# A change to a kernel

A Trainium2 kernel in Tile. Each change is traced through the code before it is run; then its result is given, and at the end why.

## The inputs

From the reference program:

~~~python
D_MODEL = 2048
BATCH = 1
SEQ = 512
DEPTH = 1
DEC_BATCH = 8
DEC_SEQ = 1
PAST_LEN = 2048
PAGE_SIZE = 128
N_META = 16
HEAD_DIM = 64
N_Q_HEADS = 16
N_KV_HEADS = 4
Q_PER_KV = N_Q_HEADS // N_KV_HEADS
ATTN_WIDTH = N_Q_HEADS * HEAD_DIM
KV_WIDTH = N_KV_HEADS * HEAD_DIM
WINDOW = 128
BLOCK = 128
ROPE_THETA = 10000.0
SSM_WIDTH = D_MODEL // 2
SSM_GROUP = 16
N_SSM_GROUPS = SSM_WIDTH // SSM_GROUP
SSM_STATE = 64
EPS = 1e-6
Q_END = ATTN_WIDTH
K_END = Q_END + KV_WIDTH
V_END = K_END + KV_WIDTH
ZA_END = V_END + ATTN_WIDTH
U_END = ZA_END + SSM_WIDTH
ZS_END = U_END + SSM_WIDTH
GA_END = ZS_END + D_MODEL
IN_WIDTH = GA_END + D_MODEL
IN_SPLITS = (Q_END, K_END, V_END, ZA_END, U_END, ZS_END, GA_END)
kernel_name = "hybrid_swa_sink_s5_meta_decode_step"
~~~

The reference program's inputs, by name, type and shape:

~~~text
x_prompt: float32 [1, 512, 2048]
x_sample: float32 [8, 1, 2048]
cache_win_k: float32 [1, 8, 128, 4, 64]
cache_win_v: float32 [1, 8, 128, 4, 64]
cache_meta_k: float32 [1, 8, 16, 4, 64]
cache_meta_v: float32 [1, 8, 16, 4, 64]
state_ssm_re: float32 [1, 8, 64, 64]
state_ssm_im: float32 [1, 8, 64, 64]
meta_tokens: float32 [16, 2048]
norm_gain: float32 [1, 2048]
w_in: float32 [1, 2048, 8704]
q_norm_gain: float32 [1, 64]
k_norm_gain: float32 [1, 64]
sinks: float32 [1, 16]
a_re: float32 [1, 64, 64]
a_im: float32 [1, 64, 64]
log_dt: float32 [1, 64]
b_re: float32 [1, 64, 64, 16]
b_im: float32 [1, 64, 64, 16]
c_re: float32 [1, 64, 16, 64]
c_im: float32 [1, 64, 16, 64]
d_skip: float32 [1, 1024]
w_glu: float32 [1, 1024, 1024]
b_glu: float32 [1, 1024]
w_attn_out: float32 [1, 1024, 2048]
w_ssm_out: float32 [1, 1024, 2048]
w_out: float32 [1, 2048, 2048]
~~~

## The kernel

This version passes the check below. Parts that the changes do not touch are left out, as marked.

~~~python
import math
from contextlib import ExitStack
import numpy as np
import concourse.bass as bass
import concourse.tile as tile
from concourse import mybir
F32 = mybir.dt.float32
F32R = mybir.dt.float32r
I32 = mybir.dt.int32
AF = mybir.ActivationFunctionType
ALU = mybir.AluOpType
AX = mybir.AxisListType
# ... lines 13 to 16 left out
CH = 268
# ... lines 18 to 76 left out
    def tile(self, shape, dt, name=None):
        n = int(np.prod(shape[1:]))
        if name not in self.at:
            spot = self.spots.get(name)
            if spot:
                base, o = spot
                if base not in self.at:
                    self.at[base] = self.take(self.spots[base, "size"])
                self.at[name] = self.at[base][:, o:]
            else:
                self.at[name] = self.take(n)
        t = self.at[name][:, 0:n]
        return shaped(t if dt == F32 else t.bitcast(dt), shape[1:])
# ... lines 90 to 111 left out
def ssm_prep(nc, K, tmp, psum, dram, R, ident, a_prm, later):
# ... lines 113 to 199 left out
    def powers(tab, z, cnt, tag):
# ... lines 201 to 203 left out
        for i in range(3):
            nz = tmp.tile([P, 2, 32], F32, name=f"{tag}z{i}")
            cmul(v, tmp, nz, zs[-1], zs[-1][:, 0], zs[-1][:, 1], (32,), "c32_")
            zs.append(nz)
# ... lines 208 to 269 left out
def ssm_consts(nc, pool, dram, R, D, ub, a_bT, a_bN, a_cT, e32, d_skip, later, free):
# ... lines 271 to 287 left out
    def times(dst, src, x):
        nc.scalar.activation(out=dst, in_=src, func=AF.Copy, scale=x)
# ... lines 290 to 303 left out
    while not free():
# ... lines 305 to 311 left out
    r1 = pool.tile([P, 2, 512], F32, name="rt1", bufs=1)
    r2 = pool.tile([P, 2, 512], F32, name="rt2", bufs=1)
    v.tensor_tensor(out=r1, in0=B, in1=bc(f4[:, 0], 1, 2), op=ALU.mult)
    v.tensor_tensor(out=r2, in0=B, in1=bc(f4[:, 1], 1, 2), op=ALU.mult)
    v.tensor_tensor(out=B[:, 0], in0=r1[:, 0], in1=r2[:, 1], op=ALU.subtract)
    v.tensor_tensor(out=B[:, 1], in0=r1[:, 1], in1=r2[:, 0], op=ALU.add)
# ... lines 318 to 349 left out
    def outer(dst, i, j):
        v.tensor_tensor(out=dst, in0=bc(x[:, i], 3, 6), in1=bc(y[:, j], 2, 11), op=ALU.mult)
# ... lines 352 to 366 left out
def ssm_load(nc, U, uD):
    src = uD.rearrange("(a q) c -> q a c", a=4)
    for r in range(4):
        s, c = divmod(r, 2)
        rows, o = U[32 * r:32 * r + 32], c * CH
        nc.gpsimd.dma_start(out=rows[:, :, 12:8 + NC], in_=src[:, :, o + 8 + 128 * s:o + 136 + 128 * s])
        nc.gpsimd.dma_start(out=rows[:, :, 8:12], in_=src[:, :, o + 4 * s:o + 4 * s + 4])
    for rows, k in ((U[0:32], 0), (U[96:128], 8 + NC)):
        for c in range(2):
            nc.gpsimd.dma_start(out=rows[:, :, k + 4 * c:k + 4 * c + 4], in_=src[:, :, c * CH + 264:c * CH + CH])
def ssm_block(nc, pool, R, D, ub, y_out, later):
    v = nc.vector
    U, T = R["U"][ub % 2], R["T"][ub % 2]
# ... lines 380 to 465 left out
    dst = y_out.rearrange("(a q) c -> q a c", a=4)
    for r in range(4):
        s, c = divmod(r, 2)
        o = 260 * c + 128 * s
        nc.sync.dma_start(out=dst[:, :, o:o + 128], in_=ga[32 * r:32 * r + 32, :, 12:8 + NC])
    for c in range(2):
        nc.sync.dma_start(out=dst[:, :, 260 * c + 256:260 * c + 260], in_=ga[0:32, :, 4 * c:4 * c + 4])
    yield 0.8
NEG = -1.0e30
def rsqrt_dve(nc, pool, out, v_, shape, tag, end="t", iters=3):
    v = nc.vector
    t = pool.tile(shape, F32, name=tag + end)
    oi, vi = out.bitcast(I32), v_.bitcast(I32)
    v.tensor_scalar(out=oi, in0=vi, scalar1=1, scalar2=None, op0=ALU.arith_shift_right)
    v.tensor_scalar(out=oi, in0=oi, scalar1=-1.0, scalar2=1597463007.0, op0=ALU.mult, op1=ALU.add)
    for _ in range(iters):
        v.tensor_tensor(out=t, in0=v_, in1=out, op=ALU.mult)
        v.scalar_tensor_tensor(out=t, in0=t, scalar=-0.5, in1=out, op0=ALU.mult, op1=ALU.mult)
        v.scalar_tensor_tensor(out=out, in0=t, scalar=1.5, in1=out, op0=ALU.add, op1=ALU.mult)
def sample_heads(nc, pool, dram, smc, idn, raw, rk, rq, ps, later):
# ... lines 486 to 489 left out
    for c in range(2):
        cols = slice(4 * c, 4 * c + 4)
        src, swap = (raw[:, k, :, c, 264:268].rearrange("n p j -> p n j") for k in range(2))
        nc.gpsimd.dma_start(out=x[:, :, cols], in_=src)
        for bl in (slice(0, 2), slice(4, 12)):
            nc.gpsimd.dma_start(out=sw[:, bl, cols], in_=swap[:, bl])
        for e in range(2):
            half = slice(64 * e, 64 * e + 64)
            for dst, r, w in ((rb[half, 4:12, cols], rq, 260), (rb[half, 0:2, cols], rk, CH)):
                s = r[e::2, c * w + w - 4:c * w + w]
                nc.gpsimd.dma_start(out=dst, in_=s.unsqueeze(0).to_broadcast([64] + list(s.shape)))
# ... lines 501 to 503 left out
    for dst, bl, n in ((qs, slice(4, 12), 0), (kvs[:, 0:2], slice(0, 2), 2)):
        v.tensor_scalar(out=dst, in0=x[:, bl], scalar1=smc[:, n:n + 1], scalar2=smc[:, 4:5], op0=ALU.mult, op1=ALU.mult)
        v.tensor_scalar(out=sw[:, bl], in0=sw[:, bl], scalar1=smc[:, n + 1:n + 2], scalar2=smc[:, 5:6], op0=ALU.mult,
                        op1=ALU.mult)
        v.tensor_tensor(out=dst, in0=dst, in1=sw[:, bl], op=ALU.add)
        v.tensor_tensor(out=dst, in0=dst, in1=rb[:, bl], op=ALU.mult)
# ... lines 510 to 583 left out
class Attn:
# ... lines 585 to 629 left out
    def keys(self, k_out):
        nc, v = self.nc, self.nc.vector
        rows = [self.load(e, CH, lambda h: self.rk[2 * e + h]) for e in range(2)]
        yield None
        for e in range(2):
            sb = yield from self.rope(rows[e], CH, self.C["kg"], self.C["kgs"])
            nc.sync.dma_start(out=k_out[e], in_=sb)
            for h in range(2):
# ... lines 638 to 645 left out
                for dst, src in zip(tm(KH, own), (*T, M)):
                    nc.scalar.copy(out=dst, in_=src)
                for dst, src, hi in zip(tm(KL, own), (*T, M), tm(KH, own)):
                    v.tensor_tensor(out=dst, in0=src, in1=hi.bitcast(F32), op=ALU.subtract)
# ... lines 650 to 675 left out
    def queries(self, kv):
        nc, v = self.nc, self.nc.vector
        for j in range(2):
            sb = yield from self.rope(self.pre[j], 260, self.C["qg"], self.C["qgs"], True)
            for h in range(2):
                q = self.pool.tile([P, 4, P], F32R, name=f"QT{2 * j + h}", bufs=1)
                hi, lo = (slice(0, 64), slice(64, 128)) if h == 0 else (slice(64, 128), slice(0, 64))
                src = sb[hi]
                qv = q.rearrange("p b x -> p (b x)")
                nc.scalar.copy(out=qv[hi], in_=src)
                v.tensor_tensor(out=qv[lo], in0=src, in1=qv[hi].bitcast(F32), op=ALU.subtract)
# ... lines 687 to 723 left out
    def turn(self, kv, b, Pn, Pm):
# ... lines 725 to 735 left out
        if b:
            pp = pool.tile([P, 4, P], F32, name="pp", bufs=1)
            nc.scalar.copy(out=pp, in_=pt)
            parts.append((self.V[b - 1][:, 64 * kv:64 * kv + 64], pp))
# ... lines 740 to 755 left out
    def blocks(self, kv, last):
        for b in range(4):
# ... lines 758 to 771 left out
            if b == 0:
                while not self.gated(kv):
# ... lines 774 to 789 left out
    def sample(self, oD):
# ... lines 791 to 803 left out
        for e in range(2):
            part = slice(64 * e, 64 * e + 64)
            src = ps[part, 0, 0:128].rearrange("p (c j b e) -> p e b c j", c=2, j=4, e=2)[:, e]
            for c in range(2):
                v.scalar_tensor_tensor(out=self.oT[part, :, c, 256:260], in0=src[:, :, c], scalar=4.0, in1=zs[part, :, c],
# ... lines 809 to 829 left out
class Background:
    def __init__(self, tc, lanes=3):
        self.tc, self.after = tc, ()
        self.lanes = [[] for _ in range(lanes)]
        self.credit, self.fair, self.cap = 0.0, True, 3.0
    def add(self, gen, lane=0):
        self.lanes[lane].append(gen)
    def step(self, budget):
        self.credit = min(self.credit, self.cap) + budget
        ways = list(self.lanes)
        while any(ways) and self.credit > 0:
            for q in ways if self.fair else ways[:1]:
                if not q or self.credit <= 0:
                    continue
                try:
                    with ExitStack() as st:
                        for ins in self.after:
                            st.enter_context(self.tc.issue_after(ins))
                        cost = next(q[0])
                except StopIteration:
                    q.pop(0)
# ... lines 851 to 856 left out
    def drain(self):
        while any(self.lanes):
            self.step(1e6)
        self.credit = 0.0
class Stream:
# ... lines 862 to 879 left out
    def fill(self, n):
        while self.made < min(self.limit, self.i + n):
            self.make(self.made)
            self.made += 1
    def get(self, ahead=None):
        self.fill(1 + (self.ahead if ahead is None else ahead))
        self.i += 1
        return self.parts.pop(self.i - 1)
class Quads:
# ... lines 889 to 896 left out
    def load(self, upto):
        while self.loaded < min(upto, 4 * self.n):
# ... lines 899 to 909 left out
    def make(self, r):
        nc = self.nc
        q, s = divmod(r, 7)
        if self.LOADS[s] is not None:
            self.load(4 * q + self.LOADS[s] + 4)
        if r < 7 and self.fourth:
            s = (0, 1, 2, 5, 3, 4, 6)[s]
        t = self.raw[4 * q + self.SRC[s]]
        pool, bufs = (self.pool, 3) if r % (3 + self.mp) < 3 else (self.more, self.mp)
        hi = pool.tile([P, 8, P], F32R, name="whi", bufs=bufs)
        lo = pool.tile([P, 8, P], F32R, name="wlo", bufs=bufs)
        with self.tc.high_priority(offset=HIGH):
            for oi in self.SUMS[s]:
                if r < 7 and self.fourth and oi == (2, 0):
                    nc.gpsimd.dma_start(out=self.raw[2], in_=self.w[self.first], accum_op=ALU.add)
                    continue
                o, i = (self.raw[4 * q + j] for j in oi)
                nc.vector.tensor_tensor(out=o, in0=o, in1=i, op=ALU.add)
            nc.scalar.copy(out=hi, in_=t)
            nc.vector.tensor_tensor(out=lo, in0=t, in1=hi.bitcast(F32), op=ALU.subtract)
        self.parts[r] = hi, lo
    def upto(self, n):
        while self.made < min(7 * self.n, n):
            self.make(self.made)
            self.made += 1
    def get(self, ahead=3):
        self.upto(self.i + 1 + ahead)
        self.i += 1
        return self.parts.pop(self.i - 1)
def trunk(tc, A, O):
    nc = tc.nc
    v = nc.vector
    PS, DR = bass.MemoryType.PSUM, bass.MemoryType.DRAM
    st = ExitStack()
    ent = st.enter_context
    cst = ent(tc.tile_pool(name="cst", bufs=1))
    wp = ent(tc.tile_pool(name="wp", bufs=2))
    ev = ent(tc.tile_pool(name="ev", bufs=2))
    dram = ent(tc.tile_pool(name="dram", bufs=1, space=DR))
    auxc, mmc = (tc.tile_pool(name=n, bufs=b, space=PS) for n, b in (("auxp", 1), ("mmp", 2)))
    aux, mmp = auxc.__enter__(), mmc.__enter__()
    bg = Background(tc)
    bud, grain = [BUDGET], [4]
    ws = Stream(tc, nc, wp, A["w"])
    def const(name, pool=cst, dt=F32, bufs=None):
        t = pool.tile(list(A[name].shape), dt, name="k_" + name, bufs=bufs)
        nc.sync.dma_start(out=t, in_=A[name])
        return t
    R_ = cst.tile([P, 2, CH], F32, name="R")
    at = att = oT = orp = None
    gD = dram.tile([48, P, 520], F32, name="gD")
    yD = dram.tile([8, P, 520], F32, name="yD")
    warm = cst.tile([P, 1], F32, name="warm")
    nc.gpsimd.memset(warm, 0.0)
    nc.scalar.activation(out=warm, in_=warm, func=AF.Tanh)
    xn = tc.tile_pool(name="xn", bufs=1)
    xp = xn.__enter__()
    xh, xl = (xp.tile([P, 8, 3, CH], F32R, name=n) for n in ("xh", "xl"))
    quarter = {}
    def quarters():
        for t, n in ((xh, "xhq"), (xl, "xlq")):
            quarter[id(t)] = xp.tile([P, 8, CH], F32R, name=n)
    quarters()
    def xk(t, kt, c, w0):
        if (kt % 2, c) == (0, 1):
            return quarter[id(t)][:, kt // 2, w0:CH]
        return t[:, kt // 2, (0, 1 + c)[kt % 2], w0:CH]
    def xkeep(kt, src, c):
        g = gain[:, kt:kt + 1]
        if c is None and kt % 2:
            dst = [(t[:, kt // 2, 1:3] for t in (xh, xl))]
            src = [src]
        else:
            cs = range(2) if c is None else (c,)
            dst = [[xk(t, kt, c, 0) for t in (xh, xl)] for c in cs]
            src = [src[:, c] for c in cs] if len(cs) > 1 else [src]
        dst = [list(d) for d in dst]
        for (h, l), s in zip(dst, src):
            nc.scalar.activation(out=h, in_=s, func=AF.Copy, scale=g)
        yield
# ... lines 990 to 996 stand in the diff
        for h in range(n):
            wh, wl = ws.get()
            for k in range(8):
                kt = 8 * h + k
                first, last = kt == 0, kt == 8 * n - 1
                for (wt, xo, f, l) in ((wh, hi_of, first, False), (wh, lo_of, False, False), (wl, hi_of, False, last)):
                    for c in range(2):
                        m = nc.tensor.matmul(ps[:, c, 0:W], lhsT=wt[:, k], rhs=xo(kt, c), start=f, stop=l)
                if k % grain[0] == grain[0] - 1:
                    bg.last = m.ins
# ... lines 1007 to 1013 stand in the diff
    def mm_x(w0, **kw):
        return mm(2, lambda k, c: xk(xh, k, c, w0), lambda k, c: xk(xl, k, c, w0), w0, **kw)
    def flat(t):
        return t.rearrange("p c w -> p (c w)")
    def halves(t):
        return t.rearrange("p (c w) -> p c w", c=2)
    nx = 0
    def xblock(**kw):
        nonlocal nx
        i, nx = XORDER[nx], nx + 1
        ps = mm_x(8, **kw)
        with tc.high_priority(offset=HIGH):
            evac(i, ps)
    def evac(i, ps, z=None):
        z = z or ev.tile([P, 2, 260], F32, name="z")
        v.tensor_tensor(out=z, in0=ps, in1=R_[:, :, 8:CH], op=ALU.mult)
        if not 16 <= i < 32:
            nc.scalar.activation(out=z, in_=z, func=AF.Tanh, scale=0.5)
        else:
            t = ev.tile([P, 2, 260], F32, name="t")
            nc.scalar.activation(out=t, in_=z, func=AF.Tanh, scale=0.5)
            v.scalar_tensor_tensor(out=z, in0=t, scalar=1.0, in1=z, op0=ALU.add, op1=ALU.mult)
        nc.sync.dma_start(out=gD[i], in_=flat(z))
    with tc.tile_pool(name="xld", bufs=2, side="right") as xld:
        ones = xld.tile([P, P], F32, name="ones", bufs=1)
        v.memset(ones, 1.0)
        wt = aux.tile([P, 512], F32, name="tr")
        for _ in range(NWARM):
            nc.tensor.matmul(wt[:, 0:P], lhsT=ones, rhs=ones, start=True, stop=True)
        acc = xld.tile([P, 2, CH], F32, name="acc", bufs=1)
        def square(kt):
            sq = acc if kt == 0 else xld.tile([P, 2, CH], F32, name="xsq")
            nc.scalar.activation(out=sq, in_=xrs[kt], func=AF.Square)
            if kt:
                v.tensor_tensor(out=acc, in0=acc, in1=sq, op=ALU.add)
        def keep(i, ps):
            t = xld.tile([P, 2, CH], F32, name="xr", bufs=NXR)
            with tc.high_priority(offset=HIGH):
                nc.scalar.copy(out=t[:, :, 0:260], in_=ps)
            early.append((i, t[:, :, 0:260]))
        xrs, early = [], []
        NB0 = 3
        ps3 = [aux.tile([P, 2, 512], F32, name="aux")] + [mmp.tile([P, 2, 512], F32, name="mm") for _ in range(2)]
        gain = cst.tile([P, 16], F32, name="gain")
        pieces = {0: 1, 1: 1, 2: 2, 4: 4, 8: 4, 12: 4}
        for kt in range(16):
            xr = xld.tile([P, 2, CH], F32, name="xr", bufs=NXR)
            xrs.append(xr)
            nc.sync.dma_start(out=xr, in_=A["x"][:, kt])
            if kt == 0:
                nc.sync.dma_start(out=gain, in_=A["gain"])
            if kt % 8 == 0:
                first = ws.made
                w3 = [ws.tiles(first + j) if kt == 0 else ws.tiles(first + j, xld) for j in range(NB0)]
                ws.made = ws.i = first + NB0
            kp = xkeep(kt, xr, None)
            next(kp)
            for j in range(NB0):
                if kt in pieces:
                    ws.piece(first + j, w3[j], slice(kt % 8, kt % 8 + pieces[kt]))
            next(kp)
            for (_, wh, wl), ps in zip(w3, ps3):
                for (wt, xo, f, l) in ((wh, xh, kt == 0, False), (wh, xl, False, False), (wl, xh, False, kt == 15)):
                    for c in range(2):
                        nc.tensor.matmul(ps[:, c, 0:260], lhsT=wt[:, kt % 8], rhs=xk(xo, kt, c, 8), start=f, stop=l)
            if kt > 1:
                square(kt - 2)
        for j in (1, 2, 0):
            keep(j, ps3[j][:, :, 0:260])
        early.sort(key=lambda e: e[0])
        square(14)
        square(15)
        idn = const("idn")
        af = acc.rearrange("p c w -> p (c w)")
        rp = [aux.tile([P, 512], F32, name=n) for n in ("tr", "wg")]
        toks = [(i, 128 * i, min(128, 2 * CH - 128 * i)) for i in range(5)]
        var = xld.tile([P, 5], F32, name="var", bufs=1)
        rt = xld.tile([P, 5], F32, name="rt", bufs=1)
        v.memset(var, 1.0)
        for i, t0, n in toks:
            nc.tensor.matmul(rp[1][0:n, 32 + i:33 + i], lhsT=af[:, t0:t0 + n], rhs=ones[:, 0:1], start=True, stop=True)
        for sl, n in ((slice(0, 4), P), (slice(4, 5), 24)):
            v.tensor_scalar(out=var[0:n, sl], in0=rp[1][0:n, 32 + sl.start:32 + sl.stop], scalar1=1.0 / 2048, scalar2=1e-6,
                            op0=ALU.mult, op1=ALU.add)
        rsqrt_dve(nc, xld, rt, var, [P, 5], "rx")
        Rf = R_.rearrange("p c w -> p (c w)")
        for i, t0, n in toks:
            dg = xld.tile([P, P], F32, name="dg")
            v.tensor_scalar(out=dg[0:n, 0:n], in0=idn[0:n, 0:n], scalar1=rt[0:n, i:i + 1], scalar2=None, op0=ALU.mult)
            nc.tensor.matmul(rp[i // 4][:, t0 % 512:t0 % 512 + n], lhsT=ones[0:n], rhs=dg[0:n, 0:n], start=True, stop=True)
        v.tensor_copy(out=Rf[:, 0:512], in_=rp[0])
        v.tensor_copy(out=Rf[:, 512:536], in_=rp[1][:, 0:24])
        for i in range(NB0, NB0 + 2):
            keep(i, mm_x(8))
        for i, t in early:
            evac(XORDER[i], t)
        nx = NB0 + 2
    C = {"idn": idn}
    e32, dsk, bglu, smc = const("e32"), const("dsk"), const("bglu"), const("smc")
    sp, Ds = None, {}
    ready, done, uDs = -1, 0, {}
    def ssm_sets():
        nonlocal ready
        for ub in range(8):
            Ds[ub] = {}
            yield from ssm_consts(nc, sp, dram, S, Ds[ub], ub, A["bT"], A["bN"], A["cT"], e32, dsk,
                                  lambda: tc.issue_after(bg.last), lambda: ub - 2 not in Ds)
            ready = ub
    def load_u():
        for ub in sorted(uDs):
            if ub < done + 2:
                ssm_load(nc, S["U"][ub % 2], uDs.pop(ub))
    def ssm(ub):
        nonlocal done
        while ready < ub:
            yield None
        yield from ssm_block(nc, sp, S, Ds[ub], ub, yD[ub], lambda: tc.issue_after(bg.last))
        del Ds[ub]
        done = ub + 1
        load_u()
    rawD = dram.tile([12, 2, P, 2, CH], F32, name="rawD")
    skD, rkD = (dram.tile([4, 2 * CH], F32, name=n) for n in ("skD", "rkD"))
    sqD, rqD = (dram.tile([16, 520], F32, name=n) for n in ("sqD", "rqD"))
    C["sel"] = const("sel")
    sqs = []
    def heads(i):
        W = CH if i < 4 else 260
        ps = mm_x(CH - W)
        sb = ev.tile([P, 2, W], F32, name="z")
        with tc.high_priority(offset=HIGH):
            v.tensor_tensor(out=sb, in0=ps, in1=R_[:, :, CH - W:], op=ALU.mult)
        nc.sync.dma_start(out=rawD[i][0][:, :, CH - W:], in_=sb)
        if i in (2, 3):
            nc.sync.dma_start(out=O["v"][i - 2], in_=sb)
            return
        for q in range(4):
            b = 32 * (q ^ 1)
            nc.sync.dma_start(out=rawD[i][1][b:b + 32, :, CH - W:], in_=sb[32 * q:32 * q + 32])
        sq = ev.tile([P, 2, W], F32, name="t")
        nc.scalar.activation(out=sq, in_=sb, func=AF.Square)
        sqs.append(sq)
        def sums():
            if "ax" not in S:
                S["ax"] = aux.tile([P, 2, 512], F32, name="aux")
            ps = S["ax"][:, 1, P:]
            for c in range(2):
                for j in range(2):
                    o = 64 * j + 32 * c
                    nc.tensor.matmul(ps[o:o + 32, 0:W], lhsT=C["sel"], rhs=sqs[j][:, c], start=True, stop=True)
            sqs.clear()
            ss = ev.tile([P, W], F32, name="z")
            nc.scalar.copy(out=ss, in_=ps[:, 0:W])
            dst = skD if i < 4 else sqD[2 * (i - 5):2 * (i - 5) + 4]
            dst = dst.rearrange("(j h) (c w) -> j c h w", j=2, c=2)
            for j in range(2):
                nc.sync.dma_start(out=dst[j], in_=ss[64 * j:64 * j + 64:16])
# ... lines 1170 to 1183 stand in the diff
                                     lambda: tc.issue_after(bg.last))
        smp.extend(qk)
        smp.extend((yield from sample_weigh(nc, smpl, dram, *qk, A["ssk"], A["kc"], A["vc"], lambda: tc.issue_after(bg.last))))
    def product(bank, W, x, first, ps=range(8)):
        for p in ps:
            for (wt, e, f, l) in ((W[0], 0, True, False), (W[0], 1, False, False), (W[1], 0, False, True)):
                m = nc.tensor.matmul(bank, lhsT=wt[:, p], rhs=x(p, e), start=first and f and p == 0,
                                     stop=l and p == 7, skip_group_check=not first and len(ps) == 8)
        bg.last = m.ins
    def quad(qs, x, banks, y, done, late=False, step=lambda: None, last=None):
        a, b, c, d = banks
        first = ((b, 0), (d, 6), (c, 3), (b, 4))
        kept = (y[0][:, 0], 1.0), (y[1][:, 0], 1.0), (y[1][:, 1], -1.0)
        def keep3(n):
            with tc.high_priority(offset=HIGH):
                nc.scalar.activation(out=kept[n][0], in_=first[n][0], func=AF.Copy, scale=kept[n][1])
        W = [qs.get() for n in range(4)] if late else []
        early = [(first[n][0], W[n], x[first[n][1]]) for n in range(3)] + [(a, W[3], x[1])] if late else []
        for p in early:
            product(*p, True, range(7))
        for n, p in enumerate(early):
            product(*p, False, range(7, 8))
            if n < 3:
                keep3(n)
        for n, (bank, k) in enumerate(first):
            if late and n < 3:
                continue
            product(bank, qs.get(), x[k], n < 3)
            if n in (0, 2):
                keep3(n)
                if n:
                    keep3(1)
            step()
        product(c, qs.get(), x[2], False)
        with tc.high_priority(offset=HIGH):
            nc.scalar.copy(out=y[0][:, 1], in_=c)
            v.tensor_tensor(out=y[0][:, 1], in0=y[0][:, 1], in1=b, op=ALU.add)
        step()
        if not late:
            product(a, qs.get(), x[1], True)
        with tc.high_priority(offset=HIGH):
            v.tensor_tensor(out=y[0][:, 0], in0=y[0][:, 0], in1=a, op=ALU.add)
            done(0)
        step()
        if last:
            last[0]()
        product(b, qs.get(), x[5], False)
        with tc.high_priority(offset=HIGH):
            if last:
                last[1](b)
            else:
                v.tensor_tensor(out=y[1], in0=y[1], in1=bc(b, 1, 2), op=ALU.subtract)
                done(1)
        step()
    tauc = tc.tile_pool(name="tau", bufs=1, side="right")
    tau = tauc.__enter__()
    tbc = tc.tile_pool(name="tb", bufs=1, side="right")
    tb = tbc.__enter__()
    tt = [tau.tile([P, 2, 4, 260], F32R, name=f"tau{p}") for p in range(8)]
    def taus():
        xgs = []
        def load(p):
            if p < 8:
                xgs.append(tb.tile([P, 2, 2, CH], F32, name="xg", bufs=4))
                with tc.issue_after(bg.last):
                    nc.sync.dma_start(out=xgs[p], in_=A["x"][:, 2 * p:2 * p + 2])
        for p in range(3):
            load(p)
        yield 0.0
        for p in range(8):
            load(p + 3)
            xg = xgs[p]
            for k in range(2):
                nc.scalar.activation(out=xg[:, k], in_=xg[:, k], func=AF.Copy, scale=gain[:, 2 * p + k:2 * p + k + 1])
            T = tb.tile([P, 4, 260], F32, name="T", bufs=2)
            b = xg.rearrange("p k c w -> p (k c) w")[:, :, 8:CH]
            v.tensor_tensor(out=T[:, 0:3:2], in0=b[:, 0:4:3], in1=bc(b[:, 1], 1, 2), op=ALU.subtract)
            v.scalar_tensor_tensor(out=T[:, 1], in0=T[:, 0], scalar=-1.0, in1=b[:, 3], op0=ALU.mult, op1=ALU.subtract)
            v.tensor_tensor(out=T[:, 3], in0=T[:, 1], in1=b[:, 2], op=ALU.add)
            nc.scalar.copy(out=tt[p][:, 0], in_=T)
            yield 1.6
            v.tensor_tensor(out=tt[p][:, 1], in0=T, in1=tt[p][:, 0].bitcast(F32), op=ALU.subtract)
            yield 1.2
    bg.add(taus())
    qs = Quads(tc, nc, A["w"], ws.i + 2 * NA, NQ, wp, 3, 2)
    ws.limit = qs.first
    for i in range(NA):
        if i == NA - 1:
            bg.drain()
            tbc.__exit__(None, None, None)
            qrc = tc.tile_pool(name="qr", bufs=1, side="right")
            qs.more = qrc.__enter__()
            qs.load(3)
            xblock(after=lambda h: qs.upto(1 + h))
        else:
            xblock()
    mmc.__exit__(None, None, None)
    prc = tc.tile_pool(name="prf", bufs=1, space=PS)
    prp = prc.__enter__()
    def xpart(k, c):
        return lambda p, e: xk((xh, xl)[e], 2 * p + k, c, 8)
    xs = [xpart(0, 0), xpart(1, 0), xpart(1, 1)] + [lambda p, e, n=n: tt[p][:, e, n] for n in range(4)]
    S = {}
    flats = [xp.tile([P, 8 * CH], F32, name="work", tag=n) for n in ("xhq", "xlq")]
    bg.add(ssm_prep(nc, kept(flats[0][:, 0:NKEPT]), Places([flats[1], flats[0][:, NKEPT:]], spots()), aux, dram, S, C["idn"],
                    A["prm"], lambda: tc.issue_after(bg.last)))
    kD = dram.tile([P, NKEPT], F32, name="kept")
    def again():
        nc.gpsimd.dma_start(out=kD, in_=flats[0][:, 0:NKEPT])
        quarters()
        raw = [qs.more.tile([P, 8, P], F32, name="raw", bufs=3).rearrange("p k n -> p (k n)") for _ in range(3)]
        raw = [raw[n // 3][:, CH * (n % 3):CH * (n % 3) + CH] for n in range(8)]
        for n, r in enumerate(raw):
            nc.sync.dma_start(out=r, in_=A["x"][:, 2 * n, 1])
        yield 0.0
        yield None
        for n, r in enumerate(raw):
            list(xkeep(2 * n, r, 1))
            yield 0.5
    for q in range(NQ):
        if q == NQ - 1:
            bg.drain()
        y = [ev.tile([P, 2, 260], F32, name="zt"[q % 2]) for n in range(2)]
        banks = {k: prp.tile([P, 512], F32, name=f"pr{(q + n) % 4}")[:, 0:260] for n, k in enumerate("bdca")}
        if q == 0:
            banks["b"] = aux.tile([P, 2, 512], F32, name="aux")[:, 0, 0:260]
        i0, nx, nst = nx, nx + 2, 0
        def step():
            nonlocal nst
            nst += 1
            if (q, nst) == (NQ - 1, 3):
                bg.add(again())
            bg.step(GBUDGET if q < NQ - 1 else 1.2)
            if q == NQ - 1:
                if nst == 1:
                    ws.i = ws.made = qs.first + 4 * NQ
                    ws.limit = NUNIT
                if nst > 4:
                    ws.fill(nst - 4)
        quad(qs, xs, [banks[k] for k in "abcd"], y, lambda n: evac(XORDER[i0 + n], y[n], y[n]), step=step)
    prc.__exit__(None, None, None)
    mmc = tc.tile_pool(name="mmp", bufs=2, space=PS)
    mmp = mmc.__enter__()
    qrc.__exit__(None, None, None)
    tauc.__exit__(None, None, None)
    bg.drain()
    smplc = tc.tile_pool(name="smpl", bufs=2)
    smpl = smplc.__enter__()
    scst = tc.tile_pool(name="scst", bufs=1, side="right")
    sc = scst.__enter__()
    kt_ = sc.tile([P, NKEPT], F32, name="kept")
    nc.sync.dma_start(out=kt_, in_=kD)
    S.update(kept(kt_))
    for n_, (kind, n) in enumerate(ORDER1):
        kw = {} if n_ else dict(pool=aux, name="aux")
        if kind == "x":
            xblock(**kw)
            continue
# ... lines 1342 to 1348 stand in the diff
            sp = spool.__enter__()
            S["T"] = [sp.tile([P, 4, P], F32, name="T") for _ in range(2)]
            S["U"] = [sp.tile([P, 4, 16 + NC], F32, name="U") for _ in range(2)]
            for T, U in zip(S["T"], S["U"]):
                for t in (T[32:64, :, 0:32], T[64:128, :, 0:64], T[96:128, :, 64:96], U[32:64, :, 0:8], U[64:128, :, 0:8],
                          U[0:64, :, 8 + NC:], U[64:96, :, 8 + NC:]):
                    nc.gpsimd.memset(t, 0.0)
            S["H"] = sp.tile([P, 4, 2, 9 + NC], F32, name="H", bufs=1)
            S["d0"] = [sp.tile([P, 8, L], F32, name="d0") for _ in range(2)]
            for t in (S["H"][:, :, :, 8], *(d[:, :, 0] for d in S["d0"])):
                nc.gpsimd.memset(t, 0.0)
            S["ax"] = S.get("ax") or aux.tile([P, 2, 512], F32, name="aux")
            S["bu"] = [aux.tile([P, 512], F32, name=n) for n in ("tr", "wg")] + [S["ax"][:, 0]]
            S["kp"] = S["ax"][:, 1, 0:P]
            bg.add(ssm_states(nc, sc, sp, S, A["h0"]), lane=1)
            bg.add(ssm_sets(), lane=1)
            grain[0] = GRAIN
        ps = mm_x(0, **kw)
        uf = sp.tile([P, 2, CH], F32, name="uf", bufs=1)
        with tc.high_priority(offset=HIGH):
            v.tensor_tensor(out=uf, in0=ps, in1=R_, op=ALU.mult)
        uD = dram.tile([P, 2 * CH], F32, name="uD", bufs=8)
        nc.gpsimd.dma_start(out=uD, in_=flat(uf))
        uDs[n] = uD
        load_u()
        bg.add(ssm(n))
    def attention():
        nonlocal at, att, oT, orp
        while not normed:
            yield None
        nc.sync.dma_start(out=O["pst"], in_=S["pst"])
        nc.sync.dma_start(out=O["sst"], in_=S["sst"])
        spool.__exit__(None, None, None)
        scst.__exit__(None, None, None)
        orp = ent(tc.tile_pool(name="orp", bufs=1, side="right"))
        oT = orp.tile([P, 8, 2, 260], F32, name="oT")
        att = tc.tile_pool(name="att", bufs=2, side="right")
        ap = att.__enter__()
        attc = const("attc", ap, bufs=1)
        C["cos"], C["sin"] = (attc[:, CH * 2 * n:CH * 2 * n + 2 * CH].rearrange("p (c w) -> p c w", c=2) for n in range(2))
        o = 4 * CH
        for nm, n in ATTC:
            C[nm] = attc[:, o:o + n]
            o += n
        C["mprev"] = C["mprev"].bitcast(I32)
        C["bd64"] = C["bd64"][0:64]
        nc.scalar.activation(out=C["sink"], in_=C["sink"], func=AF.Copy, scale=8.0)
        C["neg"] = ap.tile([P, 1], F32, name="neg", bufs=1)
        nc.gpsimd.memset(C["neg"], NEG)
        at = Attn(nc, ap, aux, dram, C, oT, gD[24:32], rawD, rkD, rqD, lambda: tc.issue_after(bg.last))
        vals = [at.values(e) for e in range(2)]
        keys = at.keys(O["k"])
        for g in (*vals, keys):
            next(g)
        yield None
        for g in vals:
            yield from g
        yield from keys
        at.gated = lambda kv: max(XORDER.index(24 + 2 * kv + n) for n in range(2)) < nx
        at.load_q(0)
        grain[0] = 4
        yield None
        for kv in range(4):
            if kv == 0:
                for _ in range(NLOAD):
                    yield None
            yield from at.queries(kv)
            while not smp:
                yield None
            if kv == 0:
                for _ in range(NDELAY):
                    yield None
            yield from at.blocks(kv, kv == 3)
        while len(smp) < 3:
            yield None
        yield from at.sample(smp[2])
        yield from attended()
    bg.fair, bg.cap = False, 2.0
    bud[0] = BUDGET2
    bg.add(attention())
# ... lines 1429 to 1434 left out
    def split(src, hi, lo):
        nc.scalar.copy(out=hi, in_=src)
        v.tensor_tensor(out=lo, in0=src, in1=hi.bitcast(F32), op=ALU.subtract)
    def attended():
        nonlocal late
        for i, (cache, out) in enumerate((("wk", "s_win_k"), ("wv", "s_win_v"))):
            with tc.issue_after(smp[3]):
# ... lines 1442 to 1452 left out
    while nx < 47:
        xblock()
    ps = mmp.tile([P, 2, 512], F32, name="mm")
    w2 = [ws.get(), ws.get(1)]
# ... lines 1457 to 1475 left out
    for b in range(8):
        yr = ev.tile([P, 520], F32, name="t")
        zr = ev.tile([P, 520], F32, name="z")
# ... lines 1479 to 1482 left out
        with tc.high_priority(offset=HIGH):
            t = ev.tile([P, 2, 260], F32, name="t")
# ... lines 1485 to 1489 left out
    for i in range(16):
        gs = ev.tile([P, 2, 260], F32, name="t")
        nc.sync.dma_start(out=flat(gs), in_=gD[i])
        ps = mm(1, part(Y2), part(Y2[8:]), 8)
        with tc.high_priority(offset=HIGH):
            z = ev.tile([P, 2, 260], F32, name="z")
            v.scalar_tensor_tensor(out=z, in0=gs, scalar=1.0, in1=ps, op0=ALU.add, op1=ALU.mult)
            nc.sync.dma_start(out=sD[i], in_=flat(z))
    bg.drain()
# ... lines 1499 to 1505 left out
    for i in range(16):
        p = i // 2
        ga = ev.tile([P, 2, 260], F32, name="t")
        nc.sync.dma_start(out=flat(ga), in_=gD[32 + i])
        sd = ev.tile([P, 2, 260], F32, name="z")
# ... lines 1511 to 1518 left out
        with tc.high_priority(offset=HIGH):
# ... lines 1520 to 1524 left out
            cb.append(c)
# ... lines 1526 to 1538 left out
    for j in range(0, 16, 2):
        xr, y = [], []
        for n in range(2):
            xr.append(ev.tile([P, 2, 260], F32, name="t"))
            nc.sync.dma_start(out=xr[n], in_=A["x"][:, j + n, :, 8:CH])
            y.append(ev.tile([P, 2, 260], F32, name="z"))
# ... lines 1545 to 1552 left out
        def finish(b):
            for c in range(2):
                v.scalar_tensor_tensor(out=y[1][:, c], in0=b, scalar=-1.0 / 16, in1=y[1][:, c], op0=ALU.mult, op1=ALU.add)
                nc.sync.dma_start(out=O["y"][j + 1][:, 260 * c:260 * c + 260], in_=y[1][:, c])
        quad(qs, [lambda p, e, n=n: cb[p][:, e, n] for n in range(7)], [banks[k] for k in "abcd"], y, done, late=j == 0,
             last=(ready, finish))
# ... lines 1559 to 1586 left out
def _layout(i):
# ... lines 1588 to 1610 left out
    parts = [np.stack([x.pop(0) for _ in range(3)], 1).reshape(6, P, 1024)] + [x.pop(0) for _ in range(n0 - 3)]
    parts.append(quads(xw[:, n0:n0 + 2 * NQ].reshape(2048, 256 * NQ)))
    del x[:2 * NQ]
    heads = np.concatenate([k, va, q])
    for kind, n in ORDER1:
        parts.append(x.pop(0) if kind == "x" else (u if kind == "u" else heads)[2 * n:2 * n + 2])
# ... lines 1617 to 1629 left out
    h["attc"] = cc(np.concatenate([h.pop(nm).reshape(P, 2 * CH) for nm in ("cos", "sin")] + [h.pop(nm) for nm, _ in ATTC], 1))
# ... lines 1631 to 1657 left out
def _results(r):
# ... lines 1659 to 1664 left out
    for nm in "kv":
        a = np.zeros((536, 256), np.float32)
        a[cols] = r[nm].reshape(256, 2 * CH).T
        kv.append(a.reshape(536, 4, 64))
# ... lines 1669 to 1676 left out
def kernel(**inputs):
# ... lines 1678 to 1681 left out
    A, O = {}, {}
    for k, a in arrays.items():
        A[k] = nc.dram_tensor("in_" + k, a.shape, mybir.dt.from_np(a.dtype), kind="ExternalInput").ap()
# ... lines 1685 to 1690 left out
~~~

## The check

Each version is built for the chip and then run in the instruction-level simulator with its race detector on. The run must end, and the outputs must be finite and agree with the reference within bounds. A version can fail by a data race, a semaphore race, a deadlock, NaN or inf, wrong values, a read of memory that it has not written, or a refusal by the build. The simulator fills memory that was never written with NaN and refuses most reads of bytes that still belong to an earlier tile. Tile gives a tile its slot at its first write; tiles of one tag take their slots in the order in which the code first writes them, while other ready work may be reordered; a deadlock over slots is found when the kernel is built.

## Change 1, to the kernel above

~~~diff
--- before.py
+++ after.py
@@ -990,7 +990,7 @@
         for (h, l), s in zip(dst, src):
             v.scalar_tensor_tensor(out=l, in0=s, scalar=g, in1=h.bitcast(F32), op0=ALU.mult, op1=ALU.subtract)
         yield
-    pend, normed = [], []
+    pend, then, normed = [], [], []
     def mm(n, hi_of, lo_of, w0, budget=None, after=None, pool=None, name=None):
         ps = pool.tile([P, 2, 512], F32, name=name) if pool else mmp.tile([P, 2, 512], F32, name="mm")
         W = CH - w0
@@ -1007,7 +1007,12 @@
                     bg.after = (ws.dve,) if at is not None else ()
                     bg.step((bud[0] if budget is None else budget) * grain[0] / 8)
             while pend and h == 0:
-                pend.pop(0)()
+                then.append(pend.pop(0)())
+            while then and h == 1:
+                f = then.pop(0)
+                if f:
+                    with tc.issue_after(ws.dve):
+                        f()
             if after:
                 after(h)
         return ps[:, :, 0:W]
@@ -1170,14 +1175,20 @@
         if i % 2:
             pend.append(sums)
     def head_norms():
+        flat2 = lambda t, n: t.rearrange("a b -> (a b)").rearrange("(p n) -> p n", n=n)
+        rows = []
         for src, dst, p, n in ((skD, rkD, 67, 32), (sqD, rqD, P, 65)):
-            r1 = ev.tile([p, n], F32, name="z")
-            r2 = ev.tile([p, n], F32, name="z")
-            flat2 = lambda t: t.rearrange("a b -> (a b)").rearrange("(p n) -> p n", n=n)
-            nc.sync.dma_start(out=r1, in_=flat2(src))
-            v.tensor_scalar(out=r1, in0=r1, scalar1=1.0 / 64, scalar2=1e-6, op0=ALU.mult, op1=ALU.add)
-            rsqrt_dve(nc, ev, r2, r1, [p, n], "t", "")
-            nc.sync.dma_start(out=flat2(dst), in_=r2)
+            rows.append((ev.tile([p, n], F32, name="t"), dst, p, n))
+            nc.sync.dma_start(out=rows[-1][0], in_=flat2(src, n))
+        def finish():
+            for r1, dst, p, n in rows:
+                r2 = ev.tile([p, n], F32, name="z")
+                v.tensor_scalar(out=r1, in0=r1, scalar1=1.0 / 64, scalar2=1e-6, op0=ALU.mult, op1=ALU.add)
+                rsqrt_dve(nc, ev, r2, r1, [p, n], "z", "")
+                nc.sync.dma_start(out=flat2(dst, n), in_=r2)
+            normed.append(1)
+            bg.add(samples(), lane=2)
+        return finish
     smp = []
     def samples():
         qk = yield from sample_heads(nc, smpl, dram, smc, C["idn"], rawD, rkD, rqD, S["ax"][:, 1, P:],
@@ -1342,7 +1353,7 @@
         if kind == "h":
             heads(n)
             if n == 11:
-                pend.extend((head_norms, lambda: bg.add(samples(), lane=2), lambda: normed.append(1)))
+                pend.append(head_norms)
             continue
         if sp is None:
             spool = tc.tile_pool(name="ssm", bufs=2, side="right")
~~~

### Trace

**Step 1. The hunks, in order.**
- Hunk 1: a new Python list `then` beside `pend` and `normed`.
- Hunk 2: in `mm`, results of `pend` calls at h == 0 go into `then`. At h == 1 the non-None ones are called inside `tc.issue_after(ws.dve)`.
- Hunk 3: `head_norms` is cut in two. The loads of skD and sqD go into two `ev` tiles of tag "t". `finish` allocates `r2` in tag "z", the `rsqrt_dve` scratch in "z" (it was "t"), stores to rkD and rqD, sets `normed` and adds `samples()` to lane 2.
- Hunk 4: `pend` gets `head_norms` alone.

**Step 2. Control flow of `then`.** Does every deferred call run?
After an odd head i, `sums` is appended to `pend`. `sums` returns None, so `then` = [None], and h == 1 pops it; `if f` skips it. After n == 11, `pend` = [sums, head_norms]. The next `mm` at h == 0 runs both, giving `then` = [None, finish]; at h == 1 both are popped and `finish` runs once.

A call with n = 1 would leave `then` standing, but `mm(1, ...)` occurs only in the late loops. Those come after ORDER1 and after `while nx < 47`. The "x", "h" and "u" kinds all go through `mm_x`, which passes n = 2. If head 11 ends ORDER1, the first following `xblock` takes it; the contents of ORDER1 are not printed. `then` is mutated and never rebound, so no `nonlocal` is needed.

**Step 3. Shapes and names in the split.** skD is [4, 536], 2144 elements = 67 × 32. sqD is [16, 520], 8320 = 128 × 65. `flat2(t, n)` now takes n as an argument, so the two views differ as they should; a lambda capturing the loop's last n would have been wrong inside `finish`, but `finish` unpacks n from its own row and passes it. Each `r1` is wholly written by its DMA before `tensor_scalar` reads it. In `rsqrt_dve`, `tag + end` = "z" + "" = "z", shape [p, n]. `out` is written by the shift before it is read, and `t` by the multiply before it is read. No unwritten bytes are read.

**Step 4. Tag "t", two slots.** Can the two held `r1` tiles starve another "t" tile?
Heads 10 and 11 each write one `sq`, filling both slots. `sums` reads both with matmuls, which frees them. Then r1(k) and r1(q) take the two slots by DMA. They live until `finish` has read them for the last time, so a third "t" writer traced before `finish` would be the danger.

Between the calls, only h == 0's remaining lines, the h == 1 `ws.get()`, its matmuls and `bg.step` are traced. Background generators given at this point are the ssm ones, which draw on `sp`, `sc` and `dram`. `attention()` spins on `while not normed` until `finish` has run, and `samples` is not yet added. `evac`, the user of "t" in an xblock, is called only after `mm` returns. Nothing is wedged in between.

**Step 5. Tag "z", two slots.** The order of first writes is: sb(10), sb(11), ss, then in `finish` r2(k), t(k), r2(q), t(q).
- ss takes sb(10)'s slot after its DMAs and Square.
- r2(k) takes sb(11)'s.
- t(k) takes ss's, after the two DMAs to sqD.
- r2(q) takes t(k)'s, after the last Newton step for k.
- t(q) takes r2(k)'s, after the store to rkD.

At most two are live at once, because `r1` no longer sits in "z". With `r1` still in "z", three would be needed; `name="t"` on the rows avoids that. The next `evac` z waits for r2(q)'s store or t(q), and neither waits for `evac`. The chain runs one way.

**Step 6. The edge to `ws.dve`.** Could `finish` wait for something that waits for `finish`?
`issue_after` orders the DVE instructions of `finish` behind the DVE instruction `ws.dve`, traced earlier by the weight stream. The same object is already handed to `issue_after` through `bg.after`, so its type fits. A cycle would need that weight split to need an `evac` traced after `finish`: for instance a weight slot freed only by matmuls two `mm` calls later, whose PSUM slot of "mm" needs the present `evac`.

At the h == 1 `get`, the stream is filled a few units ahead. All matmuls of the current unit are traced before `finish`, and their PSUM bank waits on an evacuation two calls back. The depth and buffer count of `Stream` are left out, so the exact slot predecessor cannot be written down. Nothing printed suggests a reach of two `mm` calls. The edge is NoSync and adds to the tracked data dependencies without replacing one.

**Step 7. DRAM ordering.** The loads of r1 follow the stores of `ss` in the trace, for skD at head 1 and sqD through the last `sums`. The Trainium skill's DMA page says two DMAs are not ordered by sharing an engine or queue, so a semaphore must do it. skD, sqD, rkD and rqD are tiles of the `dram` pool, and their accesses are tracked as RAW dependencies. Readers of rkD and rqD are `sample_heads`, added after the stores are traced, and `Attn`, constructed after `normed`. Both are traced later than the writes they need.

**Step 8. Later start of lane 2 and attention.** `normed` is set half an `mm` later, and `bg.add(samples())` inside the `issue_after` block only stores a generator; its instructions are traced by later `bg.step` calls outside that block. `attention()` is in lane 0 behind the ssm blocks, so closing `spool` still follows them. `while not smp` yields until lane 2 produces. `bg.drain()` comes well after `finish`, so no endless Python spin on `normed` appears.

**Step 9. Neighbours and legality.** The added DVE work is the old arithmetic on SBUF fp32 tiles starting at partition 0. `sums`' use of PSUM is untouched, and no new PSUM access arises. Tag sizes do not grow: 65 floats sit under the 536 of the existing "z" and "t" tiles.

**Step 10. Weighing.** No fault is found. The riskiest new access is the pair of `r1` tiles holding both "t" slots across the h == 1 half; it is closed by `evac` being called only after `mm` returns. The remaining doubt is the `ws.dve` edge against unprinted stream depths. The forecast is that the version passes.

Verdict before the run: it passes the check (chance of passing: 88 in 100).

### Result

The version passed the check. It also gave the right result on a Trainium2 chip.

## Why change 1 passed

A near version produced NaN or inf:

~~~text
NonfiniteError: rqD_918 has 2048 nan elements, 100%
~~~

From that version to this one:

~~~diff
--- before.py
+++ after.py
@@ -1188,4 +1188,5 @@
                 nc.sync.dma_start(out=flat2(dst, n), in_=r2)
             normed.append(1)
+            bg.add(samples(), lane=2)
         return finish
     smp = []
@@ -1353,5 +1354,5 @@
             heads(n)
             if n == 11:
-                pend.extend((head_norms, lambda: bg.add(samples(), lane=2)))
+                pend.append(head_norms)
             continue
         if sp is None:
~~~

The easiest break lies in splitting `head_norms`: the stores to rkD and rqD move into `finish`, which `mm` calls at the end of h == 1, while `pend` still empties at the end of h == 0. Between the two, the h == 1 half calls `bg.step`, which traces whatever lanes hold.

The near version left `lambda: bg.add(samples(), lane=2)` in `pend`, so lane 2 got the generator at h == 0. `sample_heads` could then be traced during h == 1, before `nc.sync.dma_start(out=flat2(dst, n), in_=r2)` existed. Tile takes dependencies from access history, so a read traced before its write gets no edge to it and meets DRAM that nothing has filled.

The message fits: the first reads in that loop take `r[e::2, ...]` of rq, 8 rows by 4 columns broadcast to 64 partitions, and 64 × 8 × 4 = 2048 elements, all NaN. That this is the exact read is likely; the message names only rqD.

The passing version puts `bg.add(samples(), lane=2)` after the store loop in `finish`, so the reads follow both stores in the trace and Tile orders them. `normed.append(1)`, also in `finish`, does the same for `Attn`. The deciding rule comes from the code and Tile's dependency tracking; no skill page is needed.

The trace in hindsight. Step 7 decided it: readers are "added after the stores are traced". Step 4 also saw that "`samples` is not yet added" during the half where the near version failed. Step 10, however, ranked the two `r1` tiles riskiest and did not name the place of `bg.add`, which the near run shows to be the tighter point.

Step 5 is false in "With `r1` still in "z", three would be needed": `rows` holds both, so r1(k), r1(q), r2(k) and t(k) would be live, four. Step 2 is too broad in "After an odd head i, `sums` is appended": head 3 returns before `pend.append(sums)`, which does no harm.

Step 6 guessed the reach of `Stream`, part of whose lines are left out. Step 2 and the slot order in step 5 lean on ORDER1, not printed. The pass settles that the `ws.dve` edge builds without deadlock and the slots suffice; the chip run also gave the right result.

To carry over. When a producer is split and its writes are deferred to a later callback, check that every generator that reads those DRAM tiles is queued, or passes a guard such as `while not normed`, only after the deferred writes are traced, counting the background steps that run in between.
